# A change to a kernel

A Trainium2 kernel in Tile. Each change is traced through the code before it is run; then its result is given, and at the end why.

## The inputs

From the reference program:

~~~python
D_MODEL = 1024
BATCH = 1
SEQ = 1024
DEPTH = 2
CHUNK = 64
Q_BLOCK = 128
N_MIXERS = 2
N_A = (DEPTH + 1) // 2
N_B = DEPTH // 2
MLA_HEADS = 8
MLA_NOPE = 128
MLA_ROPE = 64
MLA_V = 128
MLA_Q_RANK = 384
MLA_KV_RANK = 256
MLA_IN = MLA_Q_RANK + MLA_KV_RANK + MLA_ROPE
ROPE_THETA = 10000.0
DIFF_HEADS = 8
DIFF_HEAD_DIM = 64
DIFF_V = 2 * DIFF_HEAD_DIM
DIFF_IN = 3 * DIFF_HEADS * 2 * DIFF_HEAD_DIM
D_FF = -(-8 * D_MODEL // (3 * 256)) * 256
ALPHA = (2 * DEPTH) ** 0.25
BETA = (8 * DEPTH) ** -0.25
LN_EPS = 1e-5
RMS_EPS = 1e-6
NEG_BIG = -1e30
kernel_name = "hybrid_mla_diffattn_deepnorm_encoder"
_drawn_inputs = setup_inputs
def setup_inputs(seed: int = 0) -> dict:
    key = jax.random.key(seed)
    ks = jax.random.split(key, 24)
    n = jax.random.normal
    f = jnp.float32
    d = D_MODEL
    return {
        "x": n(ks[0], (BATCH, SEQ, d), f),
        "mla_w_in": n(ks[1], (N_A, d, MLA_IN), f) * d ** -0.5,
        "mla_g_q": 1.0 + 0.02 * n(ks[2], (N_A, MLA_Q_RANK), f),
        "mla_g_kv": 1.0 + 0.02 * n(ks[3], (N_A, MLA_KV_RANK), f),
        "mla_w_uq": n(ks[4], (N_A, MLA_Q_RANK, MLA_HEADS * (MLA_NOPE + MLA_ROPE)), f) * MLA_Q_RANK ** -0.5,
        "mla_w_ukv": n(ks[5], (N_A, MLA_KV_RANK, MLA_HEADS * (MLA_NOPE + MLA_V)), f) * MLA_KV_RANK ** -0.5,
        "mla_w_o": n(ks[6], (N_A, MLA_HEADS * MLA_V, d), f) * (MLA_HEADS * MLA_V) ** -0.5 * BETA,
        "diff_w_in": n(ks[7], (N_B, d, DIFF_IN), f) * d ** -0.5,
        "diff_lam_q1": 0.1 * n(ks[8], (N_B, DIFF_HEAD_DIM), f),
        "diff_lam_k1": 0.1 * n(ks[9], (N_B, DIFF_HEAD_DIM), f),
        "diff_lam_q2": 0.1 * n(ks[10], (N_B, DIFF_HEAD_DIM), f),
        "diff_lam_k2": 0.1 * n(ks[11], (N_B, DIFF_HEAD_DIM), f),
        "diff_g_sub": 1.0 + 0.02 * n(ks[12], (N_B, DIFF_V), f),
        "diff_w_o": n(ks[13], (N_B, DIFF_HEADS * DIFF_V, d), f) * (DIFF_HEADS * DIFF_V) ** -0.5 * BETA,
        "ln_mix_g": 1.0 + 0.02 * n(ks[14], (DEPTH, d), f),
        "ln_mix_b": 0.02 * n(ks[15], (DEPTH, d), f),
        "ffn_w_gu": n(ks[16], (DEPTH, d, 2 * D_FF), f) * d ** -0.5,
        "ffn_w_down": n(ks[17], (DEPTH, D_FF, d), f) * D_FF ** -0.5 * BETA,
        "ln_ffn_g": 1.0 + 0.02 * n(ks[18], (DEPTH, d), f),
        "ln_ffn_b": 0.02 * n(ks[19], (DEPTH, d), f),
    }
def setup_inputs(seed=0):
    import zlib
    import numpy as np
    out = dict(_drawn_inputs(seed))
    spreads = {}
    factors = {'mla_g_q': 8.0, 'mla_g_kv': 8.0, 'diff_lam_k1': 8.0, 'diff_lam_q2': 8.0, 'diff_g_sub': 8.0}
    for name, (base, spread) in spreads.items():
        noise = np.random.default_rng([zlib.crc32(name.encode()), seed]).standard_normal(out[name].shape)
        drawn = base * np.exp(spread * noise) if base else spread * noise
        out[name] = __import__('jax').numpy.asarray(drawn.astype(out[name].dtype))
    for name, factor in factors.items():
        out[name] = (out[name] * factor).astype(out[name].dtype)
    return out
~~~

## The kernel

This version passes the check below. Parts that the changes do not touch are left out, as marked.

~~~python
import itertools
import math
from contextlib import ExitStack
import concourse.bass as bass
import concourse.tile as tile
from concourse import mybir
from concourse._compat import with_exitstack
F32 = mybir.dt.float32
F32R = mybir.dt.float32r
AF = mybir.ActivationFunctionType
ALU = mybir.AluOpType
PSUM = bass.MemoryType.PSUM
DRAM = bass.MemoryType.DRAM
P = 128
S = 1024
D = 1024
NTB = S // P
KD = D // P
H = 8
RQ = 384
RKV = 256
NQ = RQ // P
NKV = RKV // P
ROPE = 64
DFF = 2816
NFF = DFF // P
ALPHA = 4.0 ** 0.25
LN_EPS = 1e-5
RMS_EPS = 1e-6
MLA_SCALE = float(192.0 ** -0.5)
LAMBDA_INIT = 0.8 - 0.6 * math.exp(-0.3)
BIGF = 3.0e38
PS_BUFS = (4, 2, 2)
PS_BUFS_A = (2, 3, 3)
PS_BUFS_B = (3, 2, 2, 1)
LAST_ORDER = (6, 7, 4, 5, 2, 3, 0, 1)
@with_exitstack
def trunk(
    ctx: ExitStack,
    tc: tile.TileContext,
    x,
    xt_in,
    w_in_a,
    w_a1,
    w_a2,
    g_q,
    g_kv,
    w_o_a,
    w_b_qk,
    w_b_v,
    lam_q1,
    lam_k1,
    lam_q2,
    lam_k2,
    g_sub,
    w_o_b,
    ln_mix_g,
    ln_mix_b,
    w_gu,
    w_dn,
    ln_ffn_g,
    ln_ffn_b,
    c_ident,
    c_cos,
    c_sin,
    c_krope,
    c_bias_a,
    c_bias_b,
    out,
):
    nc = tc.nc
    V, A, G, T = nc.vector, nc.scalar, nc.gpsimd, nc.tensor
    cp = ctx.enter_context(tc.tile_pool(name="cp", bufs=1))
    sp = ctx.enter_context(tc.tile_pool(name="sp", bufs=8))
    ident = cp.tile([P, P], F32, tag="ident", name="ident")
    ones = cp.tile([P, P], F32, tag="ones", name="ones")
    cst = cp.tile([P, 48], F32, tag="cst", name="cst")
    edge = ctx.enter_context(tc.tile_pool(name="edge", bufs=1, side="right"))
    late = edge.tile([P, 504], F32, tag="edge", name="edge")
    wp = ctx.enter_context(tc.tile_pool(name="wp", bufs=3))
    big = ctx.enter_context(tc.tile_pool(name="big", bufs=5))
    ps, ps_bufs, ps_stack = None, None, None
    def banks(name, bufs):
        nonlocal ps, ps_bufs, ps_stack
        if ps_stack is not None:
            ps_stack.close()
        ps_stack, ps_bufs = ExitStack(), bufs
        ps = ps_stack.enter_context(tc.tile_pool(name=name, bufs=1, space=PSUM, reuse_waits="tile"))
    banks("ps0", PS_BUFS_A)
    dr = ctx.enter_context(tc.tile_pool(name="dr", bufs=1, space=DRAM))
    V.memset(ones, 1.0 / P)
    mhalf = cst[:, 0:2]
    V.memset(mhalf, -0.5)
    eps_rms = cst[:, 8:9]
    V.memset(eps_rms, RMS_EPS)
    def f32(t):
        return t.bitcast(F32)
    def big_tile(name, dt=F32R):
        return big.tile([P, 2, 1024], dt, tag="big", name=name)
    def ps_s(name):
        return ps.tile([P, 512], F32, tag="s", bufs=ps_bufs[0], name=name)
    def ps_m(name):
        return ps.tile([P, 512], F32, tag="m", bufs=ps_bufs[1], name=name)
    def ps_t(name):
        return ps.tile([P, 512], F32, tag="t", bufs=ps_bufs[2], name=name)
    def ps_o(name):
        return ps.tile([P, 512], F32, tag="o", bufs=ps_bufs[3], name=name) if len(ps_bufs) > 3 else ps_m(name)
    def spin(n, name):
        t = ps_s(name)
        for i in range(n):
            T.matmul(t[:, :P], ones, ones, start=True, stop=True)
    def small(name, n=1):
        return sp.tile([P, 2], F32, tag="small", name=name, bufs=22)[:, :n]
    newest = {}
    def load_w(src, cols, name, hi=None, lo=None, eng=None, raw=None, after=()):
        if raw is None:
            raw = wp.tile([P, 1024], F32, tag="wr", bufs=2, name=f"r_{name}")
        nc.sync.dma_start(raw[:, :cols], src)
        if hi is None:
            hi = wp.tile([P, 1024], F32R, tag="wh", name=f"h_{name}")
            lo = wp.tile([P, 1024], F32R, tag="wl", name=f"l_{name}")
        i = A.copy(hi[:, :cols], raw[:, :cols])
        j = (eng or G).tensor_tensor(lo[:, :cols], raw[:, :cols], f32(hi[:, :cols]), ALU.subtract)
        for k, key in zip((i, j), after):
            behind(k.ins, newest[key])
        return hi, lo
    def mm3(ps_out, pairs):
        n = len(pairs)
        for i, (lh, ll, rh, rl) in enumerate(pairs):
            T.matmul(ps_out, lh, rh, start=(i == 0), stop=False)
            T.matmul(ps_out, lh, rl, start=False, stop=False)
            T.matmul(ps_out, ll, rh, start=False, stop=(i == n - 1))
    def tr(ps_out, in_):
        T.transpose(ps_out, in_, ident)
    def bcast_row(pool, src, n, name, tag, eng=None):
        t = pool.tile([P, n], F32, tag=tag, name=name, bufs=1)
        (eng or nc.gpsimd).dma_start(t, src.partition_broadcast(P))
        return t
    def behind(i, j):
        tc.add_manual_dep(
            i, j.name,
            mybir.DependencyInfo(mybir.DependencyClass.NoSync, mybir.DependencyReason.DATA),
            reason="kept in program order",
        )
    def layer_norm(z, sums, junk, y, g, b, name, dst, n=1):
        nmu = small(f"nmu_{name}", 2)
        V.tensor_scalar(nmu[:, 0:1], sums[:, 0:1], sums[:, 1:2], -1.0 / (32 * D), ALU.add, ALU.mult)
        V.tensor_scalar(nmu[:, 1:2], sums[:, 0:1], sums[:, 1:2], -1.0 / D, ALU.add, ALU.mult)
        ssq = small(f"ssq_{name}", 2)
        squares = [
            A.activation(
                junk[i], z[:, i * 512:(i + 1) * 512], AF.Square,
                bias=nmu[:, 0:1], scale=1.0 / 32, accum_out=ssq[:, i:i + 1],
            )
            for i in range(2)
        ]
        centred = V.scalar_tensor_tensor(y, z, nmu[:, 1:2], g, ALU.add, ALU.mult)
        ve = small(f"ve_{name}")
        V.tensor_scalar(ve, ssq[:, 0:1], ssq[:, 1:2], LN_EPS, ALU.add, ALU.add)
        rs = small(f"rs_{name}")
        G.tensor_tensor(rs, ve, mhalf[:, 0:1], ALU.pow)
        for i in range(n):
            c = slice(i * D // n, (i + 1) * D // n)
            V.scalar_tensor_tensor(y[:, c], y[:, c], rs, b[:, c], ALU.mult, ALU.add)
            nc.sync.dma_start(dst[:, c], y[:, c])
        return squares[0].ins, centred.ins
    def to_xT(y, xT, tb, name, where):
        hf, c = tb // 4, (tb % 4) * P
        for kq in range(0, KD, 4):
            pt = where[kq // 4](f"xTp_{name}_{kq}")
            for k in range(4):
                tr(pt[:, k * P:(k + 1) * P], y[:, (kq + k) * P:(kq + k + 1) * P])
            pv = pt.rearrange("p (k t) -> p k t", k=4)
            hi = xT[0][hf][:, kq:kq + 4, c:c + P]
            lo = xT[1][hf][:, kq:kq + 4, c:c + P]
            A.copy(hi, pv)
            V.tensor_tensor(lo, pv, f32(hi), ALU.subtract)
    def new_xT(pool, name):
        t = {
            (p, hf): pool.tile([P, KD, 512], F32R, tag=f"xT{p}{hf}", name=f"xT{p}{hf}_{name}")
            for hf in range(2) for p in range(2)
        }
        return [[t[p, hf] for hf in range(2)] for p in range(2)]
    def softmax_block(lp, q_pass, s_bias, i, scale, name):
        n = (i + 1) * P
        nb = 1 if n <= 512 else 2
        w = n // nb
        l = lp.tile([P, 1024], F32, tag="l", name=f"l_{name}")
        mx = BIGF
        for b in range(nb):
            s = ps_s(f"s_{name}_{b}")
            ks = slice(b * w, (b + 1) * w)
            for j, (lh, rh) in enumerate(q_pass):
                T.matmul(s[:, :w], lh, rh[:, ks], start=(j == 0), stop=(j == len(q_pass) - 1))
            bv = s_bias[:, 896 - P * i + b * w:896 - P * i + (b + 1) * w]
# ... lines 196 to 203 left out
    def transpose_block(ptp, pts, l, i, name):
        qc = (i % 2) * P
        for jq in range(i // 4 + 1):
            nj = min(4, i + 1 - 4 * jq)
            pt = ps_t(f"pt_{name}_{jq}")
            for jj in range(nj):
                j = 4 * jq + jj
                tr(pt[:, jj * P:(jj + 1) * P], l[:, j * P:(j + 1) * P])
            for jp in range(2 * jq, 2 * jq + (nj + 1) // 2):
                n = min(2, i + 1 - 2 * jp)
                if i % 2 == 0:
                    pts[jp] = tuple(
                        ptp.tile([P, 2, 256], F32R, tag=f"pt{c}", name=f"pt{c}_{name}_{jp}") for c in "hl"
                    )
                src = pt[:, (jp % 2) * 256:(jp % 2) * 256 + n * P].rearrange("p (j q) -> p j q", j=n)
                hv, lv = (t[:, :n, qc:qc + P] for t in pts[jp])
                newest["hi"] = A.copy(hv, src).ins
                newest["lo"] = V.tensor_tensor(lv, src, f32(hv), ALU.subtract).ins
    def pv_group(pts, g, v_of, name):
        po = ps_o(f"o_{name}")
        nj = 2 * g + 2
        for j in range(nj):
            hi, lo = pts[j // 2]
            vh, vl = v_of(j)
            c = slice(P, 256) if j == nj - 1 else slice(0, 256)
            first, last = j == 0, j == nj - 1
            for a, b, st, sp_ in ((vh, hi, first, False), (vh, lo, False, False), (vl, hi, False, last)):
                T.matmul(po[:, c], a, b[:, j % 2, c], start=st, stop=sp_, skip_group_check=True)
        return po
    def attention(score, turn, mix, fill, la, hp):
        blocks = [(h, i) for h in range(H - 1) for i in range(NTB)] + [(H - 1, i) for i in LAST_ORDER]
        for fn in fill.get(-1, ()):
            fn()
        for b in range(la):
            score(*blocks[b])
        for b, (h, i) in enumerate(blocks):
            if b and i % 2 == 0:
                mix(blocks[b - 1][0], blocks[b - 1][1] // 2)
            if b + la < len(blocks):
                with tc.high_priority(hp[0]):
                    score(*blocks[b + la])
            with tc.high_priority(hp[1]):
                turn(h, i)
            for fn in fill.get(b, ()):
                fn()
        mix(blocks[-1][0], blocks[-1][1] // 2)
    def out_proj(side, w_o, o_dram, x_src, x_dst, lng, lnb, xo):
        with tc.tile_pool(name="op0", bufs=2, side=side, reuse_waits="tile") as pool:
            g = bcast_row(pool, lng, D, "mg0", "g")
            b = bcast_row(pool, lnb, D, "mb0", "b")
            wo = []
            for h in range(H):
                dst = ()
                if h in (0, 1, 2, 3, 7):
                    t = big_tile(f"wo0_{h}")
                    dst = (t[:, 0], t[:, 1])
                elif h == 6:
                    t = pool.tile([P, 2, D], F32R, tag=f"wo{h}", name=f"wo0_{h}", bufs=1)
                    dst = (t[:, 0], t[:, 1])
                wo.append(load_w(w_o[h], 1024, f"wo0_{h}", *dst, after=("exp", "scale") if h > 5 else ()))
            prev = None
            for tb in LAST_ORDER:
                nm = f"a0_{tb}"
                of = pool.tile([P, H, P], F32, tag="of", name=f"of_{nm}", bufs=2)
                src = o_dram[tb // 2][:, :, (tb % 2) * P:(tb % 2) * P + P]
                nc.sync.dma_start(of, src.rearrange("h p q -> p h q"))
                ot = pool.tile([P, 2, D], F32R, tag="oh", name=f"oh_{nm}").rearrange("p a (h q) -> p a h q", h=H)
                oh, ol = ot[:, 0], ot[:, 1]
                for hs in (slice(0, 4), slice(4, 8)):
                    i = A.copy(oh[:, hs], of[:, hs])
                    j = V.tensor_tensor(ol[:, hs], of[:, hs], f32(oh[:, hs]), ALU.subtract)
                    if prev is None:
                        behind(i.ins, newest["hi"])
                        behind(j.ins, newest["lo"])
                zy = pool.tile([P, 2, D], F32, tag="zy", name=f"zy_{nm}")
                z, y = zy[:, 0], zy[:, 1]
                nc.sync.dma_start(z, x_src[tb * P:(tb + 1) * P, :])
                sums = small(f"sum_{nm}", 2)
                junk = []
                for nh in range(2):
                    c = slice(nh * 512, nh * 512 + 512)
                    m = (ps_m if nh == 0 else ps_t)(f"zp_{nm}_{nh}")
                    junk.append(m)
                    mm3(m, [(oh[:, h, :], ol[:, h, :], wo[h][0][:, c], wo[h][1][:, c]) for h in range(H)])
                    V.scalar_tensor_tensor(
                        z[:, c], z[:, c], ALPHA, m, ALU.mult, ALU.add, accum_out=sums[:, nh:nh + 1]
                    )
                if tb == LAST_ORDER[-1]:
                    y = big_tile(f"y_{nm}", F32)[:, 0]
                layer_norm(z, sums, junk, y, g, b, nm, x_dst[tb * P:(tb + 1) * P, :])
                if prev is not None:
                    raw_x(prev[1], xo, prev[0], f"a0_{prev[0]}")
                prev = (tb, y)
        return lambda: raw_x(prev[1], xo, prev[0], f"a0_{prev[0]}")
    class OutProj:
        HEADS = H - 2
        def __init__(self, side, w_dr, o_dram, o_here, x_src, x_dst, scale):
            self.st = ExitStack()
            self.pool = self.st.enter_context(tc.tile_pool(name="op1", bufs=2, side=side, reuse_waits="tile"))
            self.o_dram, self.o_here, self.x_src, self.x_dst, self.scale = o_dram, o_here, x_src, x_dst, scale
            self.oh, self.z, self.sums, self.m = {}, {}, {}, {}
            def pooled(tag, name):
                return self.pool.tile([P, 2, D], F32R, tag=tag, name=name, bufs=1)
            def wo_load(h):
                if h < self.HEADS:
                    nc.sync.dma_start(f32(wo[h]), w_dr[h])
                    wo[h] = (wo[h][:, 0], wo[h][:, 1])
                else:
                    wo[h] = [wp.tile([P, D], F32R, tag=f"w{p}", name=f"w{p}o1_{h}") for p in "hl"]
                    for p in range(2):
                        nc.sync.dma_start(f32(wo[h][p]), w_dr[h][:, p])
            a, b = LAST_ORDER[:2]
            wo = self.wo = {}
            self.oh_b = pooled("oh", f"oh_a1_{b}")
            for h in (3, 4, 5):
                wo[h] = pooled(f"wo{h}", f"wo1_{h}")
            of = [self.of_tile(tb) for tb in (a, b)]
            for h in (0, 1, 2):
                wo[h] = pooled(f"wo{h}", f"wo1_{h}")
            self.of(a, of[0])
            wo_load(0)
            wo_load(1)
            wo_load(2)
            self.of(b, of[1])
            wo_load(3)
            self.z_load(a)
            wo_load(4)
            wo_load(5)
            self.z_load(b)
            wo_load(6)
            wo_load(7)
        def of_tile(self, tb):
            return self.pool.tile([P, self.HEADS, P], F32, tag="of", name=f"of_a1_{tb}")
        def of(self, tb, of):
            nm, n = f"a1_{tb}", self.HEADS
            src = self.o_dram[tb // 2][:n, :, (tb % 2) * P:(tb % 2) * P + P]
            nc.sync.dma_start(of, src.rearrange("h p q -> p h q"))
            first = tb in LAST_ORDER[:2]
            if tb == LAST_ORDER[0]:
                hl = [wp.tile([P, D], F32R, tag=f"w{p}", name=f"o{p}_{nm}") for p in "hl"]
            elif first:
                hl = [self.oh_b[:, p] for p in range(2)]
            else:
                t = big_tile(f"oh_{nm}")
                hl = [t[:, p] for p in range(2)]
            self.oh[tb] = [t.rearrange("p (h q) -> p h q", h=H) for t in hl]
            self.split(tb, slice(0, n), of)
        def z_load(self, tb):
            nm = f"a1_{tb}"
            if tb in LAST_ORDER[:2]:
                z = wp.tile([P, D], F32, tag="wr", name=f"z_{nm}", bufs=2)
                self.z[tb] = (z, z)
            else:
                zy = big_tile(f"zy_{nm}", F32)
                self.z[tb] = (zy[:, 0], zy[:, 1])
            nc.sync.dma_start(self.z[tb][0], self.x_src[tb * P:(tb + 1) * P, :])
            self.sums[tb] = small(f"sum_{nm}", 2)
        def split(self, tb, hs, o):
            oh, ol = (t[:, hs] for t in self.oh[tb])
            i = A.activation(oh, o, AF.Copy, scale=self.scale)
            j = V.scalar_tensor_tensor(ol, o, self.scale, f32(oh), ALU.mult, ALU.subtract)
            if tb in LAST_ORDER[2:4] and hs.start == 0:
                behind(i.ins, newest["hi"])
                behind(j.ins, newest["lo"])
        def product(self, tb, nh, heads, stop):
            if (tb, nh) not in self.m:
                where = ps_t if (nh and tb not in LAST_ORDER[:2]) or (tb, heads[0]) == (LAST_ORDER[1], self.HEADS) else ps_m
                self.m[tb, nh] = where(f"zp_a1_{tb}_{nh}_{heads[0]}")
            m, c = self.m[tb, nh], slice(nh * 512, nh * 512 + 512)
            oh, ol = self.oh[tb]
            start = heads[0] in (0, self.HEADS) and not (heads[0] and tb not in LAST_ORDER[:2])
            for h in heads:
                for a, w in ((oh, 0), (oh, 1), (ol, 0)):
                    T.matmul(
                        m, a[:, h, :], self.wo[h][w][:, c], start=(start and h == heads[0] and a is oh and w == 0),
                        stop=(stop and h == heads[-1] and a is ol), skip_group_check=True,
                    )
        def added(self, tb, nh, scale, last):
            z, c = self.z[tb][0], slice(nh * 512, nh * 512 + 512)
            kw = {"accum_out": self.sums[tb][:, nh:nh + 1]} if last else {}
            V.scalar_tensor_tensor(z[:, c], z[:, c], scale, self.m[tb, nh], ALU.mult, ALU.add, **kw)
        def early(self, tb, heads):
            for nh in range(2):
                self.product(tb, nh, heads, heads[-1] == self.HEADS - 1)
            if heads[-1] == self.HEADS - 1:
                for nh in range(2):
                    self.added(tb, nh, ALPHA, False)
                    del self.m[tb, nh]
        def late(self, tb):
            self.split(tb, slice(self.HEADS, H), self.o_here(tb))
            first = tb in LAST_ORDER[:2]
            for nh in range(2):
                self.product(tb, nh, range(self.HEADS if first else 0, H), True)
                self.added(tb, nh, 1.0 if first else ALPHA, True)
        def rest(self, lng, lnb, xo):
            gb = big_tile("gb1", F32)
            for i, src in enumerate((lng, lnb)):
                nc.gpsimd.dma_start(gb[:, i], src.partition_broadcast(P))
            prev = None
            for tb in LAST_ORDER:
                if tb not in LAST_ORDER[:2]:
                    self.of(tb, self.of_tile(tb))
                    self.z_load(tb)
                if tb != LAST_ORDER[0]:
                    self.late(tb)
                z, y = self.z[tb]
                layer_norm(z, self.sums[tb], [self.m[tb, nh] for nh in range(2)], y, gb[:, 0], gb[:, 1],
                           f"a1_{tb}", self.x_dst[tb * P:(tb + 1) * P, :])
                if prev is not None:
                    raw_x(self.z[prev][1], xo, prev, f"a1_{prev}")
                prev = tb
            self.st.close()
            return lambda: raw_x(self.z[prev][1], xo, prev, f"a1_{prev}")
    def raw_x(y, xo, tb, name):
        c = slice((tb % 4) * P, (tb % 4) * P + P)
        for kh in range(2):
            pt = ps_s(f"xTp_{name}_{kh}")
            for k in range(4):
                tr(pt[:, k * P:(k + 1) * P], y[:, (4 * kh + k) * P:(4 * kh + k + 1) * P])
            pv = pt.rearrange("p (k t) -> p k t", k=4)
            if tb >= 4:
                hi, lo = (t[:, :, c] for t in xo[kh, 0])
                A.copy(hi, pv)
                V.tensor_tensor(lo, pv, f32(hi), ALU.subtract)
                A.copy(xo["r", kh, 0][:, :, c], pv)
            elif kh == 0:
                V.tensor_tensor(xo["r", 0, 1][:, :, c], pv, xo["r", 0, 0][:, :, c], ALU.subtract)
            else:
                A.copy(xo["r", 1, 1][:, :, c], pv)
    def new_x(pools, name):
        xo = {}
        for kh in range(2):
            xo[kh, 0] = [
                pools[0].tile([P, 4, 512], F32R, tag=f"x{p}{kh}", name=f"x{p}{kh}_{name}", bufs=1) for p in "hl"
            ]
        for tag, pool, keys in (("ra", pools[1], ((1, 0), (1, 1))), ("rb", pools[2], ((0, 0), (0, 1)))):
            for kh, th in keys:
                xo["r", kh, th] = pool.tile([P, 4, 512], F32, tag=tag, name=f"xr{kh}{th}_{name}", bufs=2)
        return xo
    def split(dst, src, eng):
        hi, lo = dst
        return A.copy(hi, src).ins, eng.tensor_tensor(lo, src, f32(hi), ALU.subtract).ins
    turns = {"op": 0}
    def op_unit(src, eng, name, tags=("wh", "wl"), pool=None):
        tag = tags[turns["op"] % len(tags)]
        turns["op"] += 1
        where = wp if tag in ("wh", "wl") else pool
        t = where.tile([P, 2, 512], F32R, tag=tag, name=f"op_{name}", bufs=6 if pool is where else 3)
        newest["op"] = split((t[:, 0], t[:, 1]), src, eng)
        return t
    def swap(side):
        return "left" if side == "right" else "right"
    def ffn(side, xo, xst, pending, layer, x_src, x_dst, lng, lnb, next_x):
        nm = f"f{layer}"
        h_dr = [dr.tile([7, P, 4, 512], F32, name=f"h_dr{layer}_{g}") for g in range(3)]
        xst[2].close()
        st = ExitStack()
        pool = st.enter_context(tc.tile_pool(name=f"ff{layer}", bufs=1, side=side, reuse_waits="tile"))
        pool4 = st.enter_context(tc.tile_pool(name=f"ft{layer}", bufs=1, side=swap(side), reuse_waits="tile"))
        pool_a = xst[3]
        order = [j + 11 * i for j in range(NFF // 2) for i in range(2)]
        npre = 6
        r, tmp, ops, acc, hp, pg = {}, {}, {}, {}, {}, {}
        pg_dr = dr.tile([npre // 2, P, 4, 512], F32, name=f"pg_dr{layer}")
        def p1g0(n):
            t, i = (tmp[n], 2) if n in tmp and n > 1 else (pg[n // 2], 2 * (n % 2))
            return t[:, i], t[:, i + 1]
        def product(o, w, x, first):
            for k in range(4):
                kc = slice(k * P, (k + 1) * P)
                for a, b in ((0, 0), (0, 1), (1, 0)):
                    T.matmul(
                        o, w[:, a, kc], x[b][:, k, :], start=(first and k == 0 and (a, b) == (0, 0)),
                        stop=(k == 3 and a == 1), skip_group_check=True,
                    )
        def load(n):
            if n in r or n >= NFF:
                return
            r[n] = big_tile(f"gr{layer}_{n}", F32).rearrange("p a (b c) -> p (a b) c", b=2)
            nc.sync.dma_start(r[n], w_gu[layer, order[n]])
        def load_pre(n, eng):
            if n % 2 == 0:
                pg[n // 2] = big_tile(f"pg{layer}_{n}", F32).rearrange("p a (b c) -> p (a b) c", b=2)
            t = wp.tile([P, 2, 512], F32, tag="wr", name=f"gp{layer}_{n}", bufs=2)
            nc.sync.dma_start(t, w_gu[layer, order[n], :, :2])
            for i, pr in enumerate("12"):
                ops[n, pr] = op_unit(t[:, i], eng, f"gp{layer}_{n}_{pr}")
        begun = set()
        def prepare(n, pr):
            if n not in begun:
                begun.add(n)
                load(n + 1)
                if n < npre - 1:
                    load(n + 2)
            a11, a12, a21, a22 = (r[n][:, i] for i in range(4))
            if pr == ("5" if n < 2 else "6"):
                V.tensor_tensor(a21, a21, a22, ALU.add)
            if pr == ("3" if n < 2 else "6"):
                V.tensor_tensor(a11, a21, a11, ALU.subtract)
            if pr == "3":
                V.tensor_tensor(a12, a12, a11, ALU.subtract)
            s3 = None
            if pr == "7":
                s3 = wp.tile([P, 2, 512], F32, tag="wr", name=f"s3_{layer}_{n}", bufs=2)[:, 0]
                V.tensor_tensor(s3, a22, a11, ALU.subtract)
            src, eng = {
                "1": (a11, G), "2": (a12, G), "6": (a11, V), "7": (s3, G), "5": (a21, V), "4": (a22, G),
                "3": (a12, V),
            }[pr]
            eng = V if n < 2 else eng
            ops[n, pr] = op_unit(src, eng, f"g{layer}_{n}_{pr}")
        def consume(n, pr):
            w, nm_ = ops.pop((n, pr)), f"{layer}_{n}"
            if pr in "12":
                if pr == "1":
                    acc[n, "a"] = ps_s(f"ga{nm_}")
                    if n >= npre:
                        new_tmp(n)
                product(acc[n, "a"], w, xo["12".index(pr), 0], pr == "1")
                p1, g0 = p1g0(n)
                if pr == "1":
                    A.copy(p1, acc[n, "a"])
                else:
                    A.activation(g0, acc[n, "a"], AF.Silu)
                return
            if pr in "53":
                if pr == "5" or n < 2:
                    acc[n, "c"] = c = (ps_s if n == 1 else ps_t)(f"gc{nm_}{pr}")
                    acc.setdefault((n, "cs"), []).append(c)
                product(acc[n, "c"], w, xs["t1" if pr == "5" else "b22"], pr == "5" or n < 2)
                if n < 2:
                    return
            else:
                if pr == "6":
                    acc[n, "b"] = ps_m(f"gb{nm_}")
                    if n < npre:
                        new_tmp(n)
                product(acc[n, "b"], w, xs[{"6": "t2", "7": "t3", "4": "t4"}[pr]], pr == "6")
            u2, u3 = tmp[n][:, 0], tmp[n][:, 1]
            p1, g0 = p1g0(n)
            if n == NFF - 1 and pr in "57":
                V.tensor_tensor(u3, p1 if pr == "5" else u3, acc[n, "c" if pr == "5" else "b"], ALU.add)
            elif pr == "6":
# ... lines 547 to 564 left out
        def new_tmp(n):
            tmp[n] = pool_a.tile([P, 4, 512], F32, tag="ra", name=f"tmp{layer}_{n}", bufs=2)
            if 1 < n < npre:
                nc.sync.dma_start(tmp[n][:, 2:4], pg_dr[n // 2][:, 2 * (n % 2):2 * (n % 2) + 2])
# ... lines 569 to 584 left out
        def gates(n):
            for pr in "12":
                for i in (n, n + 1):
                    consume(i, pr)
            if n:
                nc.sync.dma_start(pg_dr[n // 2], pg[n // 2])
# ... lines 591 to 600 left out
        for key, where in (("t2", pool), ("t1", pool), ("b22", pool), ("t3", pool), ("t4", pool4)):
            xs[key] = [
                where.tile([P, 4, 512], F32R, tag=f"{key}{p}", name=f"{key}{p}_{nm}") for p in "hl"
            ]
        def part(key, k, src, eng, after=()):
            for i, j in zip(split([t[:, k] for t in xs[key]], src[:, k], eng), after):
                behind(i, j)
# ... lines 608 to 611 left out
        def second(key, dst, a, b, eng, after=()):
            for k in range(4):
                i = V.tensor_tensor(dst[:, k], a[:, k], b[:, k], ALU.subtract).ins
                for _, j in after:
                    behind(i, j)
                part(key, k, dst, eng, after[-1] if after else ())
# ... lines 618 to 623 left out
        held = [newest["op"]]
# ... lines 625 to 645 left out
        pool = st.enter_context(tc.tile_pool(name=f"fd{layer}", bufs=1, side=side, reuse_waits="tile"))
        stx = ExitStack()
        poolh = stx.enter_context(tc.tile_pool(name=f"fh{layer}", bufs=2, side=swap(side), reuse_waits="tile"))
        poolx = stx.enter_context(tc.tile_pool(name=f"fx{layer}", bufs=1, side=swap(side), reuse_waits="tile"))
# ... lines 650 to 653 left out
        tt = {
            j: poolx.tile([P, 2, 512], F32, tag=f"tt{j}", name=f"tt{layer}_{j}")
# ... lines 656 to 658 left out
        def load_down(dst, src):
            i = nc.sync.dma_start(dst, src).ins
            if in_order:
                behind(i, chain[-1])
            chain.append(i)
        def from_h(s, name, tags=tags):
            for gi, (j0, j1) in enumerate(groups):
                r = poolh.tile([P, 4, 512], F32, tag="rawh", name=f"rh{layer}_{name}_{gi}")
                load_down(r[:, :j1 - j0], h_dr[gi][s, :, :j1 - j0, :])
                for j in range(j0, j1):
                    yield op_unit(r[:, j - j0], V, f"h{layer}_{name}_{j}", tags, pool)
        def w_block(kh, cs, name):
            for gi, (j0, j1) in enumerate(groups):
                r = big_tile(f"rw{layer}_{name}_{gi}", F32).rearrange("p a (b c) -> p (a b) c", b=2)
                src = w_dn[layer, 11 * kh + j0:11 * kh + j1, :, cs].rearrange("f p c -> p f c")
                load_down(r[:, :j1 - j0], src)
                for j in range(j0, j1):
                    yield r[:, j - j0]
        def unit(src, name, eng=G, tags=tags):
            return op_unit(src, eng, f"w{layer}_{name}", tags, pool)
        def b11():
            for j in range(11):
                load_down(tt[j], w_dn[layer, j].rearrange("p (b c) -> p b c", b=2))
                yield unit(tt[j][:, 0], f"b11_{j}", V if j < early else G)
        def t1():
            for j in range(11):
                V.tensor_tensor(tt[j][:, 0], tt[j][:, 1], tt[j][:, 0], ALU.subtract)
                yield unit(tt[j][:, 0], f"t1_{j}")
        def t2():
            for j, r in enumerate(w_block(1, hi_half, "t2")):
                for i in range(2):
                    V.tensor_tensor(tt[j][:, i], r, tt[j][:, i], ALU.subtract)
                yield unit(tt[j][:, 0], f"t2_{j}")
        def t3():
            for j in range(11):
                yield unit(tt[j][:, 1], f"t3_{j}")
        def block(kh, cs, name):
            for j, r in enumerate(w_block(kh, cs, name)):
                yield unit(r, f"{name}_{j}")
        def t4():
            for j, r in enumerate(w_block(1, lo_half, "t4")):
                i = V.tensor_tensor(r, r, tt[j][:, 0], ALU.subtract).ins
                if j > 1:
                    behind(i, banks_read[-1])
                if next_x is not None:
                    yield unit(r, f"t4_{j}", G, ("o",))
                    continue
                t = poolx.tile([P, 2, 512], F32R, tag=f"tt{j}", name=f"wt4{layer}_{j}")
                split((t[:, 0], t[:, 1]), r, G)
                yield t
        def step(o, h, w, tb, first, last):
            c = slice(tb * P, (tb + 1) * P)
            for a, b_ in ((0, 0), (0, 1), (1, 0)):
                T.matmul(
                    o, h[:, a, c], w[:, b_], start=(first and (a, b_) == (0, 0)), stop=(last and a == 1),
                    skip_group_check=True,
                )
        def whole(o, hs, ws, first):
            for j, (h, w) in enumerate(zip(hs, ws)):
                for tb in range(4):
                    step(o[tb], h, w, tb, first and j == 0, j == 10)
        def rows(half, tb):
            return tb + 4 - 4 * half
        def added(half, cs, o, tb, acc=None, scale=1.0):
            n = rows(half, tb)
            banks_read.append(V.scalar_tensor_tensor(
                z[n][:, cs], z[n][:, cs], scale, o, ALU.mult, ALU.add,
                **({} if acc is None else {"accum_out": sums[n][:, acc:acc + 1]}),
            ).ins)
        def finish(tb, junk, y=None):
            y = z[tb] if y is None else y
            return layer_norm(z[tb], sums[tb], junk, y, g, b, f"{nm}_{tb}", x_dst[tb * P:(tb + 1) * P, :],
                              2 if next_x is None and tb == 3 else 1)
        def accumulators(name, tag):
            if tag == "x":
                return [ps_s(f"d{name}{layer}_{t}") for t in range(4)]
            return [(ps_m if t < 2 else ps_t)(f"d{name}{layer}_{t}") for t in range(4)]
        early = 3
        for tb in range(4):
            z[tb] = pool.tile([P, D], F32, tag="zd", name=f"z{layer}_{tb}", bufs=4)
# ... lines 739 to 743 left out
        for tb in range(4, 8):
            z[tb] = pool.tile([P, D], F32, tag="zu", name=f"z{layer}_{tb}", bufs=4)
# ... lines 746 to 750 left out
        for tb in (4, 5, 6, 7, 0, 1, 2, 3):
# ... lines 752 to 776 left out
        def last(t):
            added(1, lo_half, y4[t], t, 0)
            finish(t, [y4[t], y4[t]])
# ... lines 780 to 794 left out
        else:
# ... lines 796 to 801 left out
            with tc.high_priority(60):
                for t in range(4, 8):
                    to_xT(z[t], new, t, f"{nm}_{t}", (ps_s, ps_s))
            yb = [big_tile(f"y_{nm}_{i}", F32) for i in range(2)]
            junk = wp.tile([P, 2, 512], F32, tag="wr", name=f"junk_{nm}", bufs=2)
# ... lines 807 to 812 left out
            for t in range(4):
# ... lines 814 to 817 left out
                ))
                rest.append(lambda t=t, y=y: to_xT(y, new, t, f"{nm}_{t}", (ps_t, ps_s)))
        st.close()
        return new, rest, normed
    spin(8, "spin0")
    o_dr = [[dr.tile([H, P, 256], F32, name=f"o_dr{l}_{g}") for g in range(4)] for l in range(2)]
    wo_dr = [dr.tile([P, 2, D], F32, name=f"wo_dr{h}") for h in range(H)]
    xs_dr = [dr.tile([S, D], F32, name=f"xs_dr{l}") for l in range(3)]
    lat4 = [[big_tile(f"c{p}{hf}").rearrange("p a (b t) -> p (a b) t", b=2) for hf in range(2)] for p in range(2)]
    ast = ExitStack()
    krp = ast.enter_context(tc.tile_pool(name="krp", bufs=1))
    lat2 = [big_tile("ck_hi"), krp.tile([P, 2, S], F32R, tag="cklo", name="ck_lo")]
    kr1, kr2 = lat2[0][:, 1], lat2[1][:, 1]
    ba, cos, sin = (krp.tile([P, S], F32, tag=t, name=t) for t in ("ba", "cos", "sin"))
    def lat(p, k, t0, n):
        if k < 4:
            return lat4[p][t0 // 512][:, k, t0 % 512:t0 % 512 + n]
        return lat2[p][:, 0, t0:t0 + n]
    with tc.tile_pool(name="a0", bufs=2, side="right") as pool:
        xs, win = {}, []
        def load_x(tb, i=0, n=1):
            if tb not in xs:
                xs[tb] = (
                    pool.tile([P, D], F32R, tag="xh", name=f"xh{tb}", bufs=3),
                    pool.tile([P, D], F32R, tag="xl", name=f"xl{tb}", bufs=3),
                    pool.tile([P, D], F32, tag="x", name=f"x_{tb}", bufs=3),
                )
            xh, xl, xt = xs[tb]
            c = slice(i * D // n, (i + 1) * D // n)
            nc.sync.dma_start(xt[:, c], xt_in[tb, :, c])
            A.copy(xh[:, c], xt[:, c])
            V.tensor_tensor(xl[:, c], xt[:, c], f32(xh[:, c]), ALU.subtract)
        def load_w_in(k):
            hi = pool.tile([P, 704], F32R, tag=f"wih{k}", name=f"wih{k}", bufs=1)
            lo = pool.tile([P, 704], F32R, tag=f"wil{k}", name=f"wil{k}", bufs=1)
            raw = pool.tile([P, 704], F32, tag="wraw", name=f"wraw{k}", bufs=5)
            for c in (slice(0, 384), slice(384, 704)) if k == 0 else (slice(0, 704),):
                nc.sync.dma_start(raw[:, c], w_in_a[k][:, c])
                A.copy(hi[:, c], raw[:, c])
                (G if k > 2 and k % 2 else V).tensor_tensor(lo[:, c], raw[:, c], f32(hi[:, c]), ALU.subtract)
            win.append((hi, lo))
        load_x(0, 0, 4)
# ... lines 860 to 870 left out
        kt = pool.tile([P, NTB, P], F32, tag="kt", name="kt", bufs=1)
        nc.sync.dma_start(kt, c_krope)
        def project(tbs):
            ms = [(ps_m(f"hq{tb}"), ps_t(f"hk{tb}")) for tb in tbs]
            for k in range(KD):
                kc = slice(k * P, (k + 1) * P)
# ... lines 877 to 885 left out
        def latents(tb, hq, hk):
            junk = pool.tile([P, 384], F32, tag="junk", name=f"junk{tb}")
# ... lines 888 to 895 left out
            cn = pool.tile([P, 768], F32, tag="cn", name=f"cn{tb}")
            ra = pool.tile([P, 64], F32, tag="ra", name=f"ra{tb}")
            rb = pool.tile([P, 64], F32, tag="rb", name=f"rb{tb}")
# ... lines 899 to 906 left out
        def turn_c(tb, cn):
            hf, c, tcs = tb // 4, slice((tb % 4) * P, (tb % 4) * P + P), slice(tb * P, tb * P + P)
            for k0, nk, dst in ((0, 4, [t[hf][:, :, c] for t in lat4]), (4, 2, [t[:, :, tcs] for t in lat2])):
                pc = ps_s(f"cp{tb}_{k0}")
                for k in range(nk):
                    tr(pc[:, k * P:(k + 1) * P], cn[:, (k0 + k) * P:(k0 + k + 1) * P])
                src = pc[:, :nk * P].rearrange("p (k t) -> p k t", k=nk)
                A.copy(dst[0], src)
                V.tensor_tensor(dst[1], src, f32(dst[0]), ALU.subtract)
# ... lines 916 to 927 left out
        for tb, cn in done:
# ... lines 929 to 933 left out
    def load_late():
        nc.sync.dma_start(gs, g_sub)
        for t, src in zip(lv, (lam_q1, lam_k1, lam_q2, lam_k2)):
            nc.sync.dma_start(t, src.partition_broadcast(P))
    def make_late():
        V.tensor_scalar(gs, gs, 1.0 - LAMBDA_INIT, None, ALU.mult)
        for i in range(2):
            V.tensor_tensor(lv[2 * i], lv[2 * i], lv[2 * i + 1], ALU.mult)
            V.tensor_reduce(dots[:, i:i + 1], lv[2 * i], mybir.AxisListType.X, ALU.add)
        A.activation(dots, dots, AF.Exp)
        V.tensor_tensor(nlam, dots[:, 1:2], dots[:, 0:1], ALU.subtract)
        V.tensor_scalar(nlam, nlam, -LAMBDA_INIT, None, ALU.add)
    with ast as st:
        pool = st.enter_context(tc.tile_pool(name="a1", bufs=2, reuse_waits="tile"))
        vp = st.enter_context(tc.tile_pool(name="a1v", bufs=12, side="right", reuse_waits="tile"))
        lp = st.enter_context(tc.tile_pool(name="a1l", bufs=4, side="right", reuse_waits="tile"))
        ptp = st.enter_context(tc.tile_pool(name="a1p", bufs=5, side="right", reuse_waits="tile"))
        vt, qr, qn, kn, wts, lt, pts = {}, {}, {}, {}, {}, {}, {}
        def q_rope(pr, hf):
# ... lines 953 to 956 left out
            hs = slice(t0, t0 + 512)
            m = ps_m(f"qr{pr}_{hf}")
            mm3(m, [(wh[:, k * P:k * P + P], wl[:, k * P:k * P + P], lat(0, k, t0, 512), lat(1, k, t0, 512))
                    for k in range(NQ)])
            ra = pool.tile([P, 512], F32, tag="qra", name=f"qra{pr}_{hf}", bufs=1)
            rb = pool.tile([P, 512], F32, tag="qrb", name=f"qrb{pr}_{hf}", bufs=1)
# ... lines 963 to 966 left out
            q0 = pool.tile([P, 512], F32R, tag="qr0", name=f"qr0_{pr}_{hf}", bufs=3)
            q1 = pool.tile([P, 512], F32R, tag="qr1", name=f"qr1_{pr}_{hf}", bufs=3)
# ... lines 969 to 974 left out
        def values(pr, tb):
            wh, wl = wts["p", pr]
            m = ps_m(f"v{pr}_{tb}")
            mm3(m[:, :256], [
                (lat(0, NQ + k, tb * P, P), lat(1, NQ + k, tb * P, P),
# ... lines 980 to 982 left out
            vh = vp.tile([P, 256], F32R, tag="vh", name=f"vh{pr}_{tb}")
            vl = vp.tile([P, 256], F32R, tag="vl", name=f"vl{pr}_{tb}")
# ... lines 985 to 987 left out
        def q_nope(h, hf):
# ... lines 989 to 991 left out
            t0 = hf * 512
            m = ps_m(f"qn{h}_{hf}")
            mm3(m, [(wh[:, k * P:k * P + P], wl[:, k * P:k * P + P], lat(0, k, t0, 512), lat(1, k, t0, 512))
                    for k in range(NQ)])
            qh = pool.tile([P, 512], F32R, tag="qh", name=f"qh{h}_{hf}", bufs=3)
            ql = pool.tile([P, 512], F32R, tag="ql", name=f"ql{h}_{hf}", bufs=3)
# ... lines 998 to 1000 left out
        def k_nope(h, hf):
            wh, wl = wts["h", h]
            if hf == 0:
                kn[h] = tuple(pool.tile([P, S], F32R, tag=f"kn{p}", name=f"kn{p}_{h}") for p in range(2))
            kh, kl = kn[h]
            t0 = hf * 512
            hs = slice(t0, t0 + 512)
            m = ps_m(f"kn{h}_{hf}")
            mm3(m, [(wh[:, (3 + k) * P:(4 + k) * P], wl[:, (3 + k) * P:(4 + k) * P],
                     lat(0, NQ + k, t0, 512), lat(1, NQ + k, t0, 512)) for k in range(NKV)])
            A.copy(kh[:, hs], m)
            V.tensor_tensor(kl[:, hs], m, f32(kh[:, hs]), ALU.subtract)
        def split_wo(h):
            for p, t in enumerate(load_w(w_o_b[h], 1024, f"pwo{h}")):
                nc.sync.dma_start(wo_dr[h][:, p], f32(t))
        def score_a(h, i):
            hf, c = i // 4, slice((i % 4) * P, (i % 4) * P + P)
            (qh, ql), (kh, kl), qq = qn[h, hf], kn[h], qr[h, hf]
            l, r = softmax_block(
                lp,
                [(qh[:, c], kh), (qh[:, c], kl), (ql[:, c], kh), (qq[:, c], kr1), (qq[:, c], kr2)],
                ba, i, MLA_SCALE, f"a{h}_{i}",
            )
            n = (i + 1) * P
            newest["scale"] = G.tensor_scalar(l[:, :n], l[:, :n], r, 1.0, ALU.mult, ALU.mult).ins
            lt[h, i] = l
        def turn_a(h, i):
            transpose_block(ptp, pts.setdefault((h, i // 2), {}), lt.pop((h, i)), i, f"a{h}_{i}")
        def mix_a(h, g):
            hc = slice((h % 2) * P, (h % 2) * P + P)
            po = pv_group(pts.pop((h, g)), g, lambda j: tuple(v[:, hc] for v in vt[h // 2, j]), f"a{h}_{g}")
            ob = vp.tile([P, 256], F32, tag="ob", name=f"ob{h}_{g}", bufs=2)
            A.copy(ob, po[:, :256])
            nc.sync.dma_start(o_dr[0][g][h], ob)
        fill = {}
        def at(slot, fn, *args):
            fill.setdefault(slot, []).append(lambda: fn(*args))
        for fn, args in ((q_rope, (0, 0)), (q_nope, (0, 0)), (k_nope, (0, 0))):
            at(-1, fn, *args)
        for slot, tbs in ((0, (0, 1)), (2, (2, 3)), (3, (4, 5)), (4, (6, 7))):
# ... lines 1041 to 1062 left out
    def x_pools(name, side):
        stacks = [ExitStack() for _ in range(3)]
        pools = [
            x.enter_context(tc.tile_pool(name=f"{n}{name}", bufs=1, side=side, reuse_waits="tile"))
            for x, n in zip(stacks, ("xo", "xa", "xb"))
        ]
        return new_x(pools, name), stacks + [pools[1]]
    xst, wts = ExitStack(), {}
    def next_x():
        pool = xst.enter_context(tc.tile_pool(name="xp0", bufs=1, side="right", reuse_waits="tile"))
        wts["v", 0] = [load_w(w_b_v[0, kh], 1024, f"wbv0_{kh}") for kh in range(2)]
        return new_xT(pool, "f0")
    xo, stacks = x_pools("m0", "right")
    pending = out_proj("left", w_o_a, o_dr[0], x, xs_dr[0], ln_mix_g[0], ln_mix_b[0], xo)
    xT, rest, normed = ffn("left", xo, stacks, pending, 0, xs_dr[0], xs_dr[1], ln_ffn_g[0], ln_ffn_b[0], next_x)
    banks("ps3", PS_BUFS_B)
    with ExitStack() as st:
        lp = st.enter_context(tc.tile_pool(name="b1l", bufs=5, reuse_waits="tile"))
        pool = st.enter_context(tc.tile_pool(name="b1", bufs=2, reuse_waits="tile"))
        ptp = st.enter_context(tc.tile_pool(name="b1p", bufs=4, reuse_waits="tile"))
        bb = pool.tile([P, S], F32, tag="bb", name="bb", bufs=1)
# ... lines 1084 to 1089 left out
        q_lo = [qt[1][:, 1]] + [pool.tile([P, S], F32R, tag=f"ql{j}", name=f"ql{j}", bufs=1) for j in range(2)]
        def values_b(pr, tb):
            if ("v", pr) not in wts:
                wts["v", pr] = [load_w(w_b_v[pr, kh], 1024, f"wbv{pr}_{kh}") for kh in range(2)]
            w = wts["v", pr]
            hf, c = tb // 4, slice((tb % 4) * P, (tb % 4) * P + P)
            m = ps_m(f"bv{pr}_{tb}")
            mm3(m[:, :256], [
                (xT[0][hf][:, k, c], xT[1][hf][:, k, c],
# ... lines 1099 to 1102 left out
            vh = pool.tile([P, 256], F32R, tag="vh", name=f"bvh{pr}_{tb}", bufs=10)
            vl = pool.tile([P, 256], F32R, tag="vl", name=f"bvl{pr}_{tb}", bufs=10)
# ... lines 1105 to 1108 left out
        def proj_b(h, which, hf):
            if (which, h) not in wts:
                wts[which, h] = load_w(w_b_qk[h, which], 1024, f"wb{h}_{which}")
            wh, wl = wts[which, h]
            hs = slice(hf * 512, hf * 512 + 512)
            m = ps_m(f"bp{h}_{which}_{hf}")
            mm3(m, [(wh[:, k * P:k * P + P], wl[:, k * P:k * P + P], xT[0][hf][:, k, :], xT[1][hf][:, k, :])
                    for k in range(KD)])
# ... lines 1117 to 1136 left out
        def score_b(h, i):
# ... lines 1138 to 1142 left out
            ls = [lp.tile([P, 1024], F32, tag="l", name=f"l_b{h}_{i}_{m}") for m in range(2)]
            mx = [BIGF, BIGF]
            for b in range(nb):
                ks = slice(b * w, (b + 1) * w)
                ss = [ps_s(f"s_b{h}_{i}_{m}_{b}") for m in range(2)]
                pe = []
                for t in (q2, ql):
# ... lines 1150 to 1174 left out
        def turn_b(h, i):
            transpose_block(ptp, pts.setdefault((h, i // 2), {}), lt.pop((h, i)), i, f"b{h}_{i}")
        def mix_b(h, g):
            hc = slice((h % 2) * P, (h % 2) * P + P)
            po = pv_group(pts.pop((h, g)), g, lambda j: tuple(v[:, hc] for v in vt[h // 2, j]), f"b{h}_{g}")
            V.tensor_copy(o_rows(h, g), po[:, :256])
        def o_rows(h, g, n=1):
            return ob[:, h % 2, g * 256:(g + n) * 256]
        def last_rows(tb):
            return ob[:, :, tb * P:(tb + 1) * P]
        def norm_b(h, g0=0, g1=4):
            t = lp.tile([P, S], F32, tag="l", name=f"sq{h}_{g0}")
            sqs[h, g0] = [(t[:, (g - g0) * 256:min(g + 2, g1) * 256 - g0 * 256],
                           o_rows(h, g, min(2, g1 - g))) for g in range(g0, g1, 2)]
            for sq, o in sqs[h, g0]:
                A.activation(sq, o, AF.Square)
        def norm_b2(h, g0=0, g1=4):
            parts = []
            for i, (sq, o) in enumerate(sqs.pop((h, g0))):
                m = ps_s(f"ms{h}_{g0}_{i}")[:, :sq.shape[1]]
                T.matmul(m, ones, sq, start=True, stop=True)
                parts.append((sq, o, m))
# ... lines 1197 to 1205 left out
        def at(slot, fn, *args):
            fill.setdefault(slot, []).append(lambda: fn(*args))
        def table():
            tc.keep_in_program_order(A.add_instruction(mybir.InstLoadActFuncSet(
                name=nc.get_next_instruction_name(), act_func_set_id=6, engine=mybir.EngineType.Activation)))
        def first_values():
            for tb in range(4, 8):
                out_of_banks = values_b(0, tb)
                if tb < 7:
                    for i, j in zip(normed[tb - 3], out_of_banks):
                        behind(i, j)
# ... lines 1217 to 1219 left out
        for tb in range(4):
# ... lines 1221 to 1240 left out
        at(8 * H - 3, norm_b2, H - 1, 2, 3)
        first, second = LAST_ORDER[:2]
        proj = []
        def begin_out():
            xst.close()
            proj.append(OutProj("right", wo_dr, o_dr[1], last_rows, xs_dr[1], xs_dr[2], gs))
        b = 8 * (H - 1) - 2
        at(b - 1, begin_out)
        for slot, what, args in (
            (2, "early", (first, (0, 1))), (3, "early", (first, (2, 3))), (4, "early", (first, (4, 5))),
            (6, "early", (second, (0, 1, 2))), (7, "early", (second, (3, 4, 5))),
            (8, "late", (first,)),
        ):
# ... lines 1254 to 1262 left out
def kernel(**inputs):
# ... lines 1264 to 1268 left out
    def cc(v):
        return np.ascontiguousarray(v)
# ... lines 1271 to 1297 left out
    masked = (p < 64) & (c >= 960)
    c_bias_a = np.where(masked, f(-1e30), f(0.0)).astype(f)
    c_bias_b = np.where(masked, f(-1e30), -np.abs(896 + p - c).astype(f)).astype(f)
    arrays = {
        "x": a["x"].reshape(S, D),
# ... lines 1303 to 1332 left out
    for name, v in arrays.items():
        v = cc(v)
        dram[f"in_{name}"] = v
        args.append(nc.dram_tensor(f"in_{name}", v.shape, mybir.dt.from_np(v.dtype), kind="ExternalInput").ap())
    args.append(nc.dram_tensor("out_0_dram", (S, D), F32, kind="ExternalOutput").ap())
# ... lines 1338 to 1342 left out
~~~

## The check

Each version is built for the chip and then run in the instruction-level simulator with its race detector on. The run must end, and the outputs must be finite and agree with the reference within bounds. A version can fail by a data race, a semaphore race, a deadlock, NaN or inf, wrong values, a read of memory that it has not written, or a refusal by the build. The simulator fills memory that was never written with NaN and refuses most reads of bytes that still belong to an earlier tile. Tile gives a tile its slot at its first write; tiles of one tag take their slots in the order in which the code first writes them, while other ready work may be reordered; a deadlock over slots is found when the kernel is built.

## Change 1, to the kernel above

~~~diff
--- before.py
+++ after.py
@@ -32,7 +32,7 @@
 BIGF = 3.0e38
 PS_BUFS = (4, 2, 2)
 PS_BUFS_A = (2, 3, 3)
-PS_BUFS_B = (3, 2, 2, 1)
+PS_BUFS_B = (4, 2, 1, 1)
 LAST_ORDER = (6, 7, 4, 5, 2, 3, 0, 1)
 @with_exitstack
 def trunk(
~~~

### Trace

1. The diff has one hunk. `PS_BUFS_B` goes from `(3, 2, 2, 1)` to `(4, 2, 1, 1)`. The tuple is passed in `banks("ps3", PS_BUFS_B)`, so in that PSUM pool tag "s" goes from 3 to 4 slots, "m" stays at 2, "t" goes from 2 to 1 and "o" stays at 1. No shapes, indices or operands change.

2. Space. Each tile is `[P, 512]` F32, which is 2048 bytes per partition, one bank. New sum: 4 + 2 + 1 + 1 = 8 banks. Old sum: 3 + 2 + 2 + 1 = 8. PSUM has 8 banks of 2 KiB per partition, as the Trainium skill's PSUM page states, so the pool fits exactly. `len(ps_bufs) > 3` still holds, so `ps_o` keeps its own tag.

3. Tag "s" with 4 slots. Users printed under ps3 are `score_b` (two tiles per pass), `norm_b2` and `raw_x`. An extra slot only loosens waits. Parts of `score_b` and `norm_b2` are left out, but no line seen needs fewer slots.

4. Tag "t" in `transpose_block`. Does any trip hold two tiles at once?
   - i = 0: `range(i // 4 + 1)` gives one tile, jq = 0.
   - i = 3: one tile with nj = 4.
   - i = 7: jq = 0 and then jq = 1, two tiles in sequence.
   
   The accessors of each `pt` are its transposes, `A.copy(hv, src)` and the subtraction into `lv`. All of them come before the next `ps_t` in code order, and none needs the next tile. One slot serialises this and does not block it.

5. Tag "t" in deferred `to_xT` calls, `(ps_t, ps_s)`. If these lambdas run under ps3, each uses one "t" tile, read by its copy and its subtraction, before any later "t" tile. That closes.

6. Tag "t" in `OutProj.product`. The choice is `ps_t if (nh and tb not in LAST_ORDER[:2]) or (tb, heads[0]) == (LAST_ORDER[1], self.HEADS) else ps_m`, with `HEADS` = 6, `LAST_ORDER[:2]` = (6, 7).
   - tb = 6 (first): `early` and `late` both take "m".
   - tb = 7 (second), `early` with heads (0,1,2) and (3,4,5): heads[0] is 0 when the tiles are made, so "m". At heads[-1] = 5, `del self.m[tb, nh]` drops both.
   - tb = 7, `late`: heads are `range(6, 8)`, so heads[0] = 6 and the second condition holds for nh = 0 and nh = 1 alike. Both tiles are "t".
   - tb = 4 onward: nh = 0 takes "m" and nh = 1 takes "t", one each.

7. Must the two "t" tiles of tb = 7 be live together? `late(7)` runs product(nh=0), added(nh=0), product(nh=1), added(nh=1). If those were all the accesses, m[7,0] could be released after added(nh=0). However, `rest` then calls `layer_norm(z, self.sums[tb], [self.m[tb, nh] for nh in range(2)], ...)`, and there `A.activation(junk[i], ..., AF.Square, bias=nmu[:, 0:1], ...)` writes m[7,0] as junk[0]. That write is a further accessor of m[7,0], and a tile's release depends on all its accessors.

8. Following the dependences with one slot:
   - The first matmul into m[7,1] needs the only "t" slot, so it waits for the release of m[7,0].
   - That release waits for the Square into junk[0].
   - The Square reads `nmu`, computed from `sums[:, 0:1]` and `sums[:, 1:2]`.
   - `sums[:, 1:2]` is the `accum_out` of `added(7, 1, ...)`, which reads m[7,1].
   - m[7,1] is produced by the matmul that is waiting.
   
   The cycle closes on itself. Reordering cannot break it, because every edge is data or slot ownership. With two "t" slots, m[7,1] took the other slot and no such edge existed.

9. Is ps3 still the pool at that point? Lines 1254 to 1262 are left out and might contain a `banks` call. `rest` itself prints none between its first trip and tb = 7. Its first trip, tb = 6, uses as junk m[6,0] and m[6,1], which were made in ps3 by `("early", (first, (0, 1)))` within the attention. A `banks` call before `rest` would close the pool under tiles still to be written. ps3 therefore most plausibly still stands. The choice of "t" for both halves of tb = 7 also fits this, since the two "m" slots are then held by tb = 6 until its Squares.

10. Weighing. Bank count, legality and the other users of "t" hold. The slot cycle at `late(7)` lies on every schedule, and no race or wrong value is met before it, because slot cycles are found while the kernel is built. The forecast is a deadlock over the single "t" slot, reported at build.

Verdict before the run: it deadlocks (chance of passing: 4 in 100).

### Result

The version deadlocked.

~~~text
DeadlockException: Deadlock detected!
Tile zp_a1_7_1_6_15724 (needed by I-15725, InstMatmult from kernel.py::377) is waiting for a slot of tag 't' of pool 'ps3' (bufs=1); all of that tag's slots are held by zp_a1_7_0_6_15716.
Tile zy_a1_5_15857 (needed by I-15858, InstDMACopy from kernel.py::359) is waiting for a slot of tag 'big' of pool 'big' (bufs=5); all of that tag's slots are held by bo_10187, gb1_15698, oh_a1_4_15763, oh_a1_5_15854, zy_a1_4_15766.
Tile of_a1_0_16121 (needed by I-16122, InstDMACopy from kernel.py::340) is waiting for a slot of tag 'of' of pool 'op1' (bufs=2); all of that tag's slots are held by of_a1_2_15943, of_a1_3_16034.
Tile gp1_2_16329 (needed by I-16330, InstDMACopy from kernel.py::488) is waiting for a slot of tag 'wr' of pool 'wp' (bufs=2); all of that tag's slots are held by gp1_1_16320, z_a1_7_15054.
Tile op_gp1_1_1_16322 (needed by I-16323, InstTensorCopy from kernel.py::445) is waiting for a slot of tag 'wh' of pool 'wp' (bufs=3); all of that tag's slots are held by op_gp1_0_1_16314, who1_6_15057, who1_7_15061.
Tile op_gp1_1_2_16325 (needed by I-16326, InstTensorCopy from kernel.py::445) is waiting for a slot of tag 'wl' of pool 'wp' (bufs=3); all of that tag's slots are held by op_gp1_0_2_16317, wlo1_6_15058, wlo1_7_15062.
If the tiles on a line above must be live at the same time, raise bufs= for their tag or give some of them another tag.
  line 1338, in kernel: with tile.TileContext(nc, schedule_with_timeline_sim=True) as tc:
~~~

## Trying a fix

Step 8 found this cycle: `zp_a1_7_1_6_15724` waits for the sole "t" slot, held by `zp_a1_7_0_6_15716`. The later lines likely queue behind it. The halves need separate slots; tag "o" suits `nh` = 1, because `pv_group` is its only other printed user.

~~~diff
--- before.py
+++ after.py
@@ -368,5 +368,8 @@
         def product(self, tb, nh, heads, stop):
             if (tb, nh) not in self.m:
-                where = ps_t if (nh and tb not in LAST_ORDER[:2]) or (tb, heads[0]) == (LAST_ORDER[1], self.HEADS) else ps_m
+                if (tb, heads[0]) == (LAST_ORDER[1], self.HEADS):
+                    where = ps_o if nh else ps_t
+                else:
+                    where = ps_t if nh and tb not in LAST_ORDER[:2] else ps_m
                 self.m[tb, nh] = where(f"zp_a1_{tb}_{nh}_{heads[0]}")
             m, c = self.m[tb, nh], slice(nh * 512, nh * 512 + 512)
~~~

The halves of block 7 now hold one "t" and one "o" slot, so both sums can finish before the Squares. The last `po` precedes them and frees "o" after its copy; blocks 4 onward need one "t" each. The total stays 8 banks. The risk is `ffn` of layer 1, whose accumulators take two "t" tiles together, but its four "s" accumulators would not have fitted the old three slots, so another pool likely serves it. Chance of passing: 88 in 100.

The patched version passed the check.

The run confirms that the build and the check pass with a single "t" slot; it was not run on a chip. The patch cures the fault and keeps all four counts of the change. It gives up some freedom: block 7's second half now waits for the last `po` to leave "o". That `rest` follows that `po`, and that another pool serves layer 1's `ffn`, were guesses at left-out lines. No other printed place needs mending.

## Why change 1 failed

The deciding rule comes from how Tile releases a tile: only after all its accessors, a late write as scratch included. Two tiles of one tag therefore need two slots when any accessor of the first depends on the second. The message names the slot and its holder, not the Square; that link comes from the code. The passing kernel's second "t" slot protected the pair.

On a chip. The build stops while the instructions are being ordered, so no program exists and nothing reaches a chip.

On a chip. The build stops while the instructions are being ordered, so no program exists and nothing reaches a chip.

The trace in hindsight. The forecast was right, and by the right cause: step 6 found the two "t" tiles, and steps 7 and 8 decided the case. One detail of step 9 is false: the tiles of tb = 6 used as junk are not those made by `("early", (first, (0, 1)))`, since `early` deletes these after heads (4, 5); `("late", (first,))` makes them anew with `heads[0]` = 6. The conclusion of that step does not depend on it.

Step 9 guessed from left-out lines that `ps3` is still the pool during `late(7)`; the message settles it by naming that pool. Steps 3 and 5 also rested partly on left-out code (`score_b`, `norm_b2`, and where the deferred `to_xT` calls run). The message shows no wait on tag "s", and the patched version, with the same slot counts, builds and passes. Step 3's list of printed users of tag "s" is also short: each deferred `to_xT` with `(ps_t, ps_s)` takes one "s" tile, and `banks("ps3", PS_BUFS_B)` directly follows the `ffn` call that returns these calls in `rest`, so they cannot run before it. The verdict does not depend on this.

To carry over. When a change lowers the slots of a tag, in PSUM or in SBUF, look for more tiles of that tag that must live together than slots remain, counting late uses such as scratch output: here a Square wrote the first tile only after a sum taken from the second.
